# A change to a kernel

A Trainium2 kernel in raw Bass. Each change is traced through the code before it is run; then its result is given, and at the end why.

## The inputs

From the reference program:

~~~python
D_MODEL = 1024
BATCH = 1
SEQ = 256
DEPTH = 2
PL_DIM = 256
N_EVEN = (DEPTH + 1) // 2
N_ODD = DEPTH // 2
CONV_A_WIDTH = D_MODEL
CONV_A_KERNEL = 3
GDN_HEADS = 8
GDN_HEAD_DIM = 128
GDN_WIDTH = GDN_HEADS * GDN_HEAD_DIM
GDN_CONV_KERNEL = 4
GDN_CHUNK = 64
HGRN_HEAD_DIM = 128
HGRN_WIDTH = 2 * D_MODEL
HGRN_HEADS = HGRN_WIDTH // HGRN_HEAD_DIM
HGRN_CHUNK = 32
EVEN_IN = 4 * CONV_A_WIDTH + 4 * GDN_WIDTH + 2 * GDN_HEADS
EVEN_MIX = CONV_A_WIDTH + GDN_WIDTH
ODD_IN = 4 * HGRN_WIDTH
ODD_MIX = HGRN_WIDTH
DEEPNORM_ALPHA = (2.0 * DEPTH) ** 0.25
DEEPNORM_BETA = (8.0 * DEPTH) ** -0.25
NORM_EPS = 1e-5
N_MIXERS = 2
N_CONV_LAYERS = (DEPTH + 1) // 2
N_ATTN_LAYERS = DEPTH // 2
N_HEADS = 16
HEAD_DIM = D_MODEL // N_HEADS
MOBA_BLOCK = 256
MOBA_TOP_K = 3
Q_CHUNK = 64
CONV_WIDTH = 31
D_FF = 4 * D_MODEL
N_MOD = 6
EPS = 1e-6
_drawn_inputs = setup_inputs
def setup_inputs(seed=0):
    out = dict(first_inputs(seed))
    for name, value in second_inputs(seed + 1).items():
        if name != "x":
            out[name + "_2"] = value
    return out
def setup_inputs(seed=0):
    import zlib
    import numpy as np
    out = dict(_drawn_inputs(seed))
    spreads = {}
    factors = {'a_log': 2.769,
     'gdn_norm_g': 8.0,
     'lower_bounds': 8.0,
     'hgrn_norm_g': 8.0,
     'conv_b_in_2': 8.0,
     'conv_dw_b_2': 8.0,
     'conv_ln_g_2': 3.021,
     'conv_ln_b_2': 8.0,
     'conv_b_out_2': 8.0,
     'attn_q_norm_g_2': 8.0,
     'attn_k_norm_g_2': 8.0}
    for name, (base, spread) in spreads.items():
        noise = np.random.default_rng([zlib.crc32(name.encode()), seed]).standard_normal(out[name].shape)
        drawn = base * np.exp(spread * noise) if base else spread * noise
        out[name] = __import__('jax').numpy.asarray(drawn.astype(out[name].dtype))
    for name, factor in factors.items():
        out[name] = (out[name] * factor).astype(out[name].dtype)
    return out
~~~

## The kernel

This version passes the check below. Parts that the changes do not touch are left out, as marked.

~~~python
import numpy as np
import concourse.bass as bass
from concourse import mybir
from contextlib import ExitStack
T = 256
NR, NS = 3, 3
BW = 16448
ALPHA = 4.0 ** 0.25
NEG = -1.0e30
COLS = [("conv_a_w", 24), ("conv_b_w", 96), ("gdn_g", 1), ("lb", 32), ("hgrn_g", 1), ("ln_g", 16), ("ln_b", 16),
        ("ada_b", 96), ("mix_g", 16), ("mlp_g", 16), ("b_in", 16), ("dw", 248), ("dw_b", 8),
        ("cln_g", 8), ("cln_b", 8), ("b_out", 8), ("qn_g", 1), ("kn_g", 1), ("wbg", 128)]
# ... lines 13 to 25 left out
def constants():
# ... lines 27 to 35 left out
    lv = [((i // (2 * s) == j // (2 * s)) & ((i // s) % 2 == 1) & ((j // s) % 2 == 0)) for s in (1, 2, 4, 8, 16, 32, 64)]
    put("gm", np.concatenate(lv, 1).astype(np.float32))
    k = np.arange(256)[None, :]
    d0 = np.where(j >= i, -(j - i).astype(np.float32), np.float32(NEG))
    d1 = np.where(j + 128 >= k, -(j + 128 - k).astype(np.float32), np.float32(NEG))
    late = np.concatenate([i // 64 == j // 64, d0, d1], 1).astype(np.float32)
# ... lines 42 to 47 stand in the diff
class Signal:
    def __init__(self, name, sem, on=None):
        self.name, self.sem, self.on, self.n = name, sem, on, 0
    def tick(self, *point, on=None, by=1):
        self.n += by
        AT[self.name, point] = self.n
        if on or self.on:
            LATEST[on or self.on] = (self.sem, self.n)
        return self.sem
# ... lines 57 to 65 left out
    def tick(self, *point, on):
        LATEST[on] = self(*point)
        return self.sem
# ... lines 69 to 72 left out
        self.pe, self.ac, self.ve, self.gp = (Signal(name + e, new(name + e), e[1:]) for e in ("_pe", "_ac", "_ve", "_gp"))
class Names:
    pass
def schedule():
    units, slots, where, bank, ada_after = [], [], {}, {}, {}
    turn = [0, 3]
    def add(key, spec, banks=1, end=None):
        if spec is not None:
            where[key] = len(slots)
            slots.append((len(units), end or (key, 1)))
            units.append(spec)
        if banks:
            bank[key] = turn[0] % turn[1]
            turn[0] += 1
    for hp in range(4):
# ... lines 88 to 98 left out
    for i, (key, spec) in enumerate(fill):
# ... lines 100 to 103 left out
    turn[1] = 3
# ... lines 105 to 113 left out
    for hp in range(8):
# ... lines 115 to 124 left out
    def mlp(i):
        for g in range(5):
            if g < 4:
                for n in range(4 * g, 4 * g + 4):
                    add(("w1", i, n), ("mlp_w1", i, 0, 256 * n))
            if g:
# ... lines 131 to 139 stand in the diff
    return units, slots, where, bank, ada_after
def program(nc, xT, wst, wad, cols, rows, crow, pT, cst, late, out, plan):
    f32, fr, i32 = mybir.dt.float32, mybir.dt.float32r, mybir.dt.int32
    ALU, ACT, AX = mybir.AluOpType, mybir.ActivationFunctionType, mybir.AxisListType
    units, slots, where, bank_of, ada_after = schedule()
# ... lines 145 to 148 left out
    ada_unit = {u: n for n, u in ada_after.values()}
    slot_of_unit = {u: p for p, (u, _) in enumerate(slots)}
    ctx = ExitStack()
    with ctx:
# ... lines 153 to 160 left out
        XH = sb("XH", [128, 8, T], fr)
        XL = sb("XL", [128, 8, T], fr)
        YH = sb("YH", [128, 16, T], fr)
        YL = sb("YL", [128, 16, T], fr)
# ... lines 165 to 170 left out
        BIG = sb("BIG", [128, BW])
        RW = sb("RW", [8, 2, T])
        EP = sb("EP", [128, 4])
        PS = [ctx.enter_context(nc.psum_tensor(f"PS{i}", [128, 512], f32)) for i in range(8)]
        S = Names()
        S.raw = [Signal(f"raw{i}", new(f"raw{i}")) for i in range(NR)]
        S.x, S.inp, S.out = Signal("x", new("x")), Signal("inp", new("inp")), Signal("out", new("out"))
        S.p, S.late = [Signal(f"p{i}", new(f"p{i}")) for i in range(2)], Signal("late", new("late"))
        S.ad = [Signal(f"ad{i}", new(f"ad{i}")) for i in range(2)]
        S.mm = Signal("mm", new("mm"), "pe")
        S.hi, S.lo = Signal("hi", new("hi"), "ac"), Signal("lo", new("lo"), "ve")
        S.ah, S.al = Signal("ah", new("ah"), "ac"), Signal("al", new("al"), "ve")
        S.ada = Signal("ada", new("ada"), "ve")
        S.zero = Signal("zero", new("zero"), "gp")
        S.bank = [Bank(f"bank{i}", new(f"bank{i}")) for i in range(8)]
        S.gate, S.qkv, S.ca, S.l2, S.gdn, S.head, S.zb = (Stage(n, new) for n in ("gate", "qkv", "ca", "l2", "gdn", "head", "zb"))
        S.res, S.norm, S.pl, S.hg, S.mod, S.conv, S.mlp, S.att = (
            Stage(n, new) for n in ("res", "norm", "pl", "hg", "mod", "conv", "mlp", "att"))
# ... lines 189 to 194 left out
        def view(off, *shape):
            n = int(np.prod(shape))
            assert off + n <= BW, (off, shape)
            v = BIG[:, off:off + n]
            if len(shape) == 2:
                v = v.rearrange("p (a b) -> p a b", a=shape[0])
            return v
# ... lines 202 to 205 left out
        def two(b):
            return PS[b][:, :].rearrange("p (a b) -> p a b", a=2)
# ... lines 208 to 214 left out
        def own(name):
            return LATEST[name]
# ... lines 217 to 221 left out
        XHL, YHL, GHL = (XH, XL), (YH, YL), (YH[:, 8:16, :], YL[:, 8:16, :])
# ... lines 223 to 226 left out
        QKV = view(0, 24, T)
# ... lines 228 to 248 left out
        ATT = [view(4096 + 512 * i, 4, 128) for i in range(2)]
        AT2 = [view(5120 + 256 * i, 2, 128) for i in range(2)]
        HV = [view(5632 + 512 * i, 2, T) for i in range(2)]
        OH = [view(6656 + 512 * i, 2, T) for i in range(2)]
# ... lines 253 to 261 left out
        BG = SM[:, 0:8]
        DG = [view(10816 + NP * 128 * i, NP, 128) for i in range(2)]
# ... lines 264 to 273 stand in the diff
        def row(x, h):
            return cs("ident", h, 1, 8).broadcast_to([8, 128])
# ... lines 276 to 279 left out
        def half(pe, key, hl, k0, n, ready=None):
            p, b = where[key], bank_of[key]
            wh, wl = (w[p % NS][:, :].rearrange("p (k n) -> p k n", k=8) for w in (WH, WL))
            if n == 0:
                pe.wait_ge(*S.lo(p))
                vacate(pe, b, key)
            o = PS[b][:, n * T:(n + 1) * T]
            for k in range(8):
                if ready and n == 0:
                    ready(k)
                h, l = wh[:, k, n * 128:(n + 1) * 128], wl[:, k, n * 128:(n + 1) * 128]
                pe.matmul(o, h, hl[0][:, k0 + k, :], start=(k == 0), stop=False)
                pe.matmul(o, h, hl[1][:, k0 + k, :], start=False, stop=False)
                t = pe.matmul(o, l, hl[0][:, k0 + k, :], start=False, stop=(k == 7))
            t.then_inc(S.mm.tick(key, n), 1)
        def half_tok(pe, key, hl, n, ready=None):
            p, b = where[key], bank_of[key]
            wh, wl = (w[p % NS][:, :].rearrange("p (k n) -> p k n", k=8) for w in (WH, WL))
            if n == 0:
                pe.wait_ge(*S.lo(p))
                vacate(pe, b, key)
            o = PS[b][:, n * T:(n + 1) * T]
            for k in range(8):
                if ready and n == 0:
                    ready(k)
                h, l = (a[:, k, n * 128:(n + 1) * 128] for a in hl)
                pe.matmul(o, h, wh[:, k, :], start=(k == 0), stop=False)
                pe.matmul(o, h, wl[:, k, :], start=False, stop=False)
                t = pe.matmul(o, l, wh[:, k, :], start=False, stop=(k == 7))
            t.then_inc(S.mm.tick(key, n), 1)
        def product(pe, key, hl, k0, ready=None):
            half(pe, key, hl, k0, 0, ready)
            half(pe, key, hl, k0, 1)
        def ramp(pe, keys, hl, k0, ready):
# ... lines 314 to 316 left out
            for k in range(8):
                ready(k)
                for key in keys:
                    b = bank_of[key]
                    wh, wl = (w[where[key] % NS][:, :].rearrange("p (k n) -> p k n", k=8) for w in (WH, WL))
                    for n in range(2):
# ... lines 323 to 327 left out
                        if k == 7:
                            t.then_inc(S.mm.tick(key, n), 1)
        def split_hi(ac, p):
            if p < len(slots):
                u = slots[p][0]
                ac.wait_ge(*S.raw[u % NR](u))
                if p >= NS:
                    ac.wait_ge(*S.mm(*slots[p - NS][1]))
                ac.activation(WH[p % NS][:, :], RAW[u % NR][:, :], ACT.Copy).then_inc(S.hi.tick(p), 1)
# ... lines 337 to 354 left out
        def evicted(key):
            return S.bank[bank_of[key]](key)
        def frees(key):
            return S.bank[bank_of[key]]
# ... lines 359 to 367 left out
        def sync_program(sp):
# ... lines 369 to 378 left out
            for n in range(4):
                sp.wait_ge(*evicted(("w2", 1, 3, n)))
# ... lines 381 to 444 left out
        def pe_group(pe, g):
# ... lines 446 to 449 left out
            for w in range(2):
                yield
                sq = view(6144 + 4096 * g + 2048 * w, 4, T)
# ... lines 453 to 563 left out
        def pe_variance(pe, L):
            vacate(pe, 6, "var", L)
            for n in range(4):
# ... lines 567 to 569 left out
                t.then_inc(S.norm.pe.tick("sq", L, n), 1)
        def pe_pl(pe, i, ns):
            p = where["pl", i]
            wh, wl = (w[p % NS][:, :].rearrange("p (k n) -> p k n", k=2) for w in (WH, WL))
            if ns[0] == 0:
                pe.wait_ge(*S.lo(p))
                pe.wait_ge(*S.al("pt", i))
            for n in ns:
# ... lines 578 to 585 left out
                t.then_inc(S.mm.tick("pl", i, n), 1)
# ... lines 587 to 611 left out
        BL = {lv: 3 + (lv + 1) % 3 for lv in range(-1, 8)}
# ... lines 613 to 633 left out
        def pe_hg_proj(pe, hp):
            if hp == 0:
                ramp(pe, [("q", 0), ("f", 0)], XHL, 0, lambda k: pe.wait_ge(*S.al("x1", k // 2)))
# ... lines 637 to 643 left out
        def pe_out_odd(pe):
            for n in range(4):
                for m in range(2):
                    half(pe, ("oc", n), YHL, 0, m, (lambda k: pe.wait_ge(*S.al("hy", k // 2))) if n == 0 else None)
# ... lines 648 to 668 left out
        def pe_taps(pe, j):
            u, b = U[j % 2], 3 + j % 2
            pe.wait_ge(*S.conv.ac("dg", j))
            pe.wait_ge(*evicted(("glu", j)))
# ... lines 673 to 676 left out
        def pe_mlp(pe, i, L):
            for g in range(5):
                if g < 4:
                    if g == 0:
                        ramp(pe, [("w1", i, 0), ("w1", i, 1)], XHL, 0, lambda k: pe.wait_ge(*S.al(L, k)))
                    for n in range(4 * g if g else 2, 4 * g + 4):
                        product(pe, ("w1", i, n), XHL, 0)
                if g:
# ... lines 685 to 692 stand in the diff
                pe.wait_ge(*S.late("in"))
            for m in range(0, 4, 2):
                b = 3 + m // 2
                vacate(pe, b, "sum", n)
                for i in range(2):
                    t = pe.matmul(PS[b][:, i * T:(i + 1) * T], ones64, sq[:, m + i, :], start=True, stop=True)
                t.then_inc(S.att.pe.tick("sum", n, m), 1)
# ... lines 700 to 702 left out
            def scores(p):
                for hh in range(2):
                    c = 4 * n + p % 2
                    q, k = AQ[64 * hh:64 * hh + 64, c, :], AQ[64 * hh:64 * hh + 64, c + 2, :]
# ... lines 707 to 720 stand in the diff
                    hc = slice(64 * (2 * p + hh), 64 * (2 * p + hh) + 64)
                    o = PS[7][64 * hh:64 * hh + 64, :]
                    pe.matmul(o[:, 0:128], AV2[:, 0, hc], pt[:, hh, 0:128], start=True, stop=True)
# ... lines 724 to 738 stand in the diff
                    bg.remove(x)
        def tensor_program(pe):
            for n in range(12):
                product(pe, ("qkv", n % 3, n // 3), XHL, 0, (lambda k: pe.wait_ge(*S.al("x", k))) if n == 0 else None)
# ... lines 743 to 757 left out
            ramp(pe, [("glu", 0), ("glu", 1)], XHL, 0, lambda k: pe.wait_ge(*S.al("r0", k)))
            half(pe, ("glu", 2), XHL, 0, 0)
            pe_taps(pe, 0)
            half(pe, ("glu", 2), XHL, 0, 1)
            pe_taps(pe, 1)
            for j in range(3, 8):
                product(pe, ("glu", j), XHL, 0)
# ... lines 765 to 768 left out
            ramp(pe, [("co", 0), ("co", 1)], XHL, 0, lambda k: pe.wait_ge(*S.al("cln", k)))
            for n in range(2, 4):
                product(pe, ("co", n), XHL, 0)
# ... lines 772 to 788 stand in the diff
            for n in range(2, 4):
                product(pe, ("ao", n), YHL, 0)
            pe_sum(pe, "r3")
            pe_mlp(pe, 1, "r3")
        def after(ac, key):
            split_hi(ac, where[key] + NS)
# ... lines 795 to 799 left out
        def ac_qkv(ac, n):
            hp, w, i = n // 3, n % 3, n % 2
            key = ("qkv", w, hp)
            b = bank_of[key]
            ac.wait_ge(*S.mm(key, 1))
# ... lines 805 to 829 left out
        def ac_fill(ac):
            for key in FILL:
# ... lines 832 to 834 left out
                if key[0] == "a1":
                    ac.wait_ge(*S.mm(key, 1))
                    if j:
                        ac.wait_ge(*evicted(("a1", j - 1)))
                    ac.activation(HS[:, 0, :], two(b)[:, 0, :], ACT.Copy).then_inc(S.ca.ac.tick("h", j), 1)
                if key[0] == "a2":
                    ac.wait_ge(*S.ca.ve("ya", j))
                    ac.activation(ZA[:, j % 2, :], two(b)[:, 1, :], ACT.Copy).then_inc(S.bank[b].tick(key, on="ac"), 1)
                    if j % 2:
# ... lines 844 to 846 left out
                        ac.activation(YH[:, j - 1:j + 1, :], YA, ACT.Copy).then_inc(S.ah.tick("ya", j // 2), 1)
                if key[0] == "zb":
                    ac.wait_ge(*S.mm(key, 1))
                    ac.activation(ZB[j], two(b), ACT.Silu).then_inc(S.bank[b].tick(key, on="ac"), 1)
                after(ac, key)
                if key[0] == "zb" and j % 2:
                    for n in (j - 1, j):
                        ac.wait_ge(*S.zb.ve(n))
                        ac.activation(YH[:, 8 + 2 * n:10 + 2 * n, :], ZB[n], ACT.Copy).then_inc(S.ah.tick("zb", n), 1)
        def ac_group(ac, g):
# ... lines 857 to 860 left out
            for w in range(2):
                j = w * 8 + 4 * g
                base = 6144 + 4096 * g + 2048 * w
                sq, rs = view(base, 4, T), view(base + 1024, 4, T)
                ac.wait_ge(*S.qkv.ac("silu", 11))
                ac.activation(sq, QKV[:, j:j + 4, :], ACT.Square).then_inc(S.l2.ac.tick("sq", g, w), 1)
                yield
                for i in range(2):
                    ac.wait_ge(*S.l2.pe(g, w, i))
                    ac.activation(rs[:, 2 * i:2 * i + 2, :], two(GB[g][i]), ACT.Ln, bias=EPS6).then_inc(S.bank[GB[g][i]].tick("l2", g, w, on="ac"), 1)
# ... lines 871 to 875 left out
                t.then_inc(S.l2.ac.tick("rs", g, w), 1)
                yield
            for c in range(2):
# ... lines 879 to 886 left out
                if c == 0:
                    ac.wait_ge(*S.gdn.pe("kv", g))
                    ac.activation(QD, grp(b1), ACT.Copy).then_inc(S.bank[b1].tick("v", g, c, on="ac"), 1)
                for s in range(1, LEVELS):
                    yield
                    if s > 1:
                        ac.wait_ge(*S.gdn.pe("yy", g, c, s))
                        ac.activation(YY, grp(b2), ACT.Copy).then_inc(S.bank[b2].tick("yy", g, c, s, on="ac"), 1)
                    ac.wait_ge(*S.gdn.pe("m", g, c, s))
                    ac.activation(PP, grp(b0), ACT.Copy).then_inc(S.bank[b0].tick("pp", g, c, s, on="ac"), 1)
# ... lines 897 to 899 left out
                ac.activation(UU, grp(b0), ACT.Copy).then_inc(S.bank[b0].tick("uu", g, c, on="ac"), 1)
# ... lines 901 to 949 left out
        def ac_layer_end(ac, i):
# ... lines 951 to 958 left out
            ac.wait_ge(*S.mm(("ob", 3) if i == 0 else ("od", 3), 1))
# ... lines 960 to 966 left out
            def sigmoid(n):
                key = ("gate", i, n)
                ac.wait_ge(*S.mm(key, 1))
                if n >= 2:
                    ac.wait_ge(*S.res.ve("gate", i, n - 2))
                ac.activation(SG[n % 2], two(bank_of[key]), ACT.Sigmoid).then_inc(frees(key).tick(key, on="ac"), 1)
            def onward(n):
                ac.wait_ge(*S.res.ve("gate", i, n))
                if i == 0:
                    ac.activation(XH[:, 2 * n:2 * n + 2, :], X[:, 2 * n:2 * n + 2, :], ACT.Copy).then_inc(S.ah.tick("x1", n), 1)
# ... lines 977 to 993 left out
        def ac_hg_proj(ac, hp):
            i = hp % 2
            for w in ("q", "f", "v", "z"):
# ... lines 997 to 1000 left out
                ac.wait_ge(*S.mm(key, 1))
# ... lines 1002 to 1026 left out
        def ac_attend(ac, hp):
# ... lines 1028 to 1033 left out
            ac.activation(HSQ, two(6), ACT.Square).then_inc(S.bank[6].tick("o", hp, on="ac"), 1)
        def ac_hg_norm(ac, hp):
# ... lines 1036 to 1039 left out
            ac.activation(HR, two(7), ACT.Ln, scale=1.0 / 128, bias=EPS5).then_inc(S.bank[7].tick("hn", hp, on="ac"), 1)
            ac.wait_ge(*own("ac"))
            ac.activation(HR, HR, ACT.Exp, scale=-0.5).then_inc(S.hg.ac.tick("rs", hp), 1)
        def ac_hg_y(ac, hp):
            ac.wait_ge(*S.hg.ve("y", hp))
            ac.activation(YH[:, 2 * hp:2 * hp + 2, :], OH[hp % 2], ACT.Copy).then_inc(S.ah.tick("hy", hp), 1)
        def ac_level_out(ac, hp, lv):
            b, at = BL[lv], ATT[hp % 2]
# ... lines 1048 to 1055 left out
            if lv == 6:
                t = ac.activation(at[0:64, :, 64:128], half_[0:64, :, :], ACT.Copy)
            if lv == 7:
                t = ac.activation(AT2[hp % 2], grp(b)[:, 0:2, :], ACT.Copy)
            t.then_inc(S.bank[b].tick("lv", hp, lv, on="ac"), 1)
        def ac_hgrn(ac):
            for _ in ac_hg_proj(ac, 0):
                pass
            for hp in range(8):
                nxt = ac_hg_proj(ac, hp + 1) if hp < 7 else ac_out_odd(ac)
                for lv in range(-1, 8):
                    if lv >= 0:
                        ac_level_out(ac, hp, lv - 1)
                    if lv < (7 if hp < 7 else 5):
                        next(nxt)
                    if hp and lv == -1:
# ... lines 1072 to 1078 stand in the diff
                    next(nxt, None)
            ac_attend(ac, 7)
            next(nxt)
# ... lines 1082 to 1085 left out
            for n in range(4):
                after(ac, ("od", n))
# ... lines 1088 to 1091 left out
        def ac_diagonals(ac, j):
            for q in range(NP):
                t = ac.activation(DG[j % 2][:, q, :], cs("ident"), ACT.Copy, scale=col("dw", 31 * j + NV + q))
            t.then_inc(S.conv.ac.tick("dg", j), 1)
        def ac_conv(ac):
            for j in range(8):
                key = ("glu", j)
                ac.wait_ge(*S.mm(key, 1))
                if j >= 2:
                    ac.wait_ge(*evicted(("glu", j - 2)))
                ac.activation(SGC[j % 2], two(bank_of[key])[:, 1, :], ACT.Sigmoid, bias=col("b_in", 8 + j)).then_inc(S.conv.ac.tick("sg", j), 1)
# ... lines 1103 to 1109 left out
            for k in range(8):
# ... lines 1111 to 1113 left out
                ac.activation(XH[:, k, :], CO[:, k, :], ACT.Copy).then_inc(S.ah.tick("cln", k), 1)
        def ac_gated(ac, key, n, L):
            if L:
                if n == 3:
                    ac.preload_act_table_set(OPEN)
                ac.wait_ge(*evicted(key))
                ac_square(ac, L, n, X)
        def ac_mlp(ac, i, Lnext):
            for g in range(5):
                if g < 4:
                    for n in range(4 * g, 4 * g + 4):
                        key, o, r = ("w1", i, n), 8 * (g % 2) + 2 * (n % 4), RL[n % 2]
                        after(ac, key)
                        ac.wait_ge(*S.mm(key, 1))
                        if n >= 2:
                            ac.wait_ge(*S.al("h", i, n - 2))
                        ac.activation(r, two(bank_of[key]), ACT.Relu).then_inc(frees(key).tick(key, on="ac"), 1)
                        if g >= 2 and n % 4 == 0:
                            ac.wait_ge(*S.mm(("w2", i, g - 2, 3), 1))
                        ac.wait_ge(*S.mlp.ve("r2", i, n))
                        ac.activation(YH[:, o:o + 2, :], r, ACT.Copy).then_inc(S.ah.tick("h", i, n), 1)
                if g:
                    for n in range(4):
                        key = ("w2", i, g - 1, n)
                        if g < 4 or n < 3:
# ... lines 1139 to 1157 stand in the diff
                ac.activation(rs[:, m:m + 2, :], two(b), ACT.Ln, scale=1.0 / 64, bias=EPS6).then_inc(S.bank[b].tick("sum", n, on="ac"), 1)
            yield
            ac.wait_ge(*S.bank[4]("sum", n))
            ac.activation(rs, rs, ACT.Exp, scale=-0.5).then_inc(S.att.ac.tick("rs", n), 1)
            yield
            yield
            def rest(p):
                sc = SCB[p % 2]
                mx, rsum = (MXS[p % 2][:, a:a + 4].rearrange("p (h q) -> p h q", h=2) for a in (0, 4))
                ac.wait_ge(*S.att.ve("mx", p))
                for hh in range(2):
                    ac.activation(sc[:, hh, 0:128], sc[:, hh, 0:128], ACT.Exp, bias=mx[:, hh, 0:1], scale=0.125, accum_out=rsum[:, hh, 0:1])
# ... lines 1170 to 1192 stand in the diff
                ac.activation(XH[:, k, :], X[:, k, :], ACT.Copy).then_inc(S.ah.tick("x", k), 1)
            for p in range(NS):
# ... lines 1195 to 1216 left out
            after(ac, ("gate", 1, 3))
            ac_conv(ac)
            after(ac, ("co", 0))
            ac_gated(ac, ("co", 0), 0, "r1")
            ac_gated(ac, ("co", 1), 1, "r1")
            after(ac, ("co", 1))
            ac_gated(ac, ("co", 2), 2, "r1")
            after(ac, ("co", 2))
            ac_gated(ac, ("co", 3), 3, "r1")
            ac_rms_mod(ac, "r1", mod(0, 3))
            after(ac, ("co", 3))
# ... lines 1228 to 1244 stand in the diff
            ac_gated(ac, ("ao", 0), 0, "r3")
            ac_gated(ac, ("ao", 1), 1, "r3")
            after(ac, ("ao", 1))
            ac_gated(ac, ("ao", 2), 2, "r3")
            after(ac, ("ao", 2))
            ac_gated(ac, ("ao", 3), 3, "r3")
            ac_rms_mod(ac, "r3", mod(1, 3))
            after(ac, ("ao", 3))
            ac_mlp(ac, 1, None)
        def then(ve, key):
            split_lo(ve, where[key] + NS)
# ... lines 1256 to 1290 left out
        def ve_qkv(ve, n):
            hp, w, i = n // 3, n % 3, n % 2
            key = ("qkv", w, hp)
            ve.wait_ge(*evicted(key))
# ... lines 1295 to 1303 left out
        def ve_fill(ve):
            owed = ("qkv", 2, 3)
            for key in FILL:
# ... lines 1307 to 1310 left out
                owed = key
                yield
                if key[0] == "a1":
# ... lines 1314 to 1318 left out
                    ve.tensor_tensor(CH[:, 0, 4:260], two(b)[:, 1, :], HS[:, 0, :], ALU.mult).then_inc(S.bank[b].tick(key, on="ve"), 1)
# ... lines 1320 to 1326 left out
                if key[0] == "a2":
                    ve.wait_ge(*S.mm(key, 1))
# ... lines 1329 to 1331 left out
                    ve.tensor_tensor(YA[:, j % 2, :], two(b)[:, 0, :], AA[:, 0, :], ALU.mult).then_inc(S.ca.ve.tick("ya", j), 1)
# ... lines 1333 to 1343 left out
        def ve_residual(ve, key, first):
            n = key[1]
            x = X[:, 2 * n:2 * n + 2, :]
            ve.wait_ge(*S.mm(key, 1))
# ... lines 1348 to 1351 left out
            t.then_inc(frees(key).tick(key, on="ve"), 1)
        def ve_sum_pairs(ve, L, n, src, prev):
            ve.wait_ge(*own("ve"))
            if n == 1:
                ve.tensor_tensor(ACC, prev, src, ALU.add).then_inc(S.norm.ve.tick("acc", L, n), 1)
            if n > 1:
                ve.tensor_tensor(ACC, ACC, src, ALU.add).then_inc(S.norm.ve.tick("acc", L, n), 1)
# ... lines 1359 to 1363 left out
        def ve_group(ve, g):
# ... lines 1365 to 1368 left out
            for w in range(2):
                j = w * 8 + 4 * g
                src, rs = QKV[:, j:j + 4, :], view(6144 + 4096 * g + 2048 * w + 1024, 4, T)
# ... lines 1372 to 1449 left out
        def ve_scaled(ve, L, gain, src, lo):
            ve.wait_ge(*S.norm.ac("rstd", L))
            ve.wait_ge(*own("ve"))
            for k in range(9):
                if k < 8:
                    stt(ve, XC[:, k, :], src[:, k, :], gain(k), NRS, ALU.mult, ALU.mult).then_inc(S.norm.ve.tick("v", L, k), 1)
# ... lines 1456 to 1462 left out
        def ve_layer_end(ve, i):
            L = f"ln{i}"
            ve.wait_ge(*S.ah("pt", i))
            ve.tensor_tensor(YL[:, 0:2, :], PTB, YH[:, 0:2, :].bitcast(f32), ALU.subtract).then_inc(S.al.tick("pt", i), 1)
# ... lines 1467 to 1471 left out
            for n in range(4):
                key, sg, x = ("gate", i, n), SG[n % 2], X[:, 2 * n:2 * n + 2, :]
                ve.wait_ge(*evicted(key))
# ... lines 1475 to 1489 left out
        def ve_hg_proj(ve, hp):
# ... lines 1491 to 1498 left out
            ve.wait_ge(*evicted(("f", hp)))
# ... lines 1500 to 1545 left out
        def ve_level_out(ve, hp, lv):
            if lv >= 5:
                return
            b, at = BL[lv], ATT[hp % 2]
            if lv < 0:
                ve.wait_ge(*S.hg.gp("at", hp))
                t = ve.copy_predicated(at, bm(cs("ident").bitcast(i32), 4), grp(b))
            else:
# ... lines 1554 to 1558 left out
                to = at.rearrange("p m (b i s) -> p m b i s", i=2, s=w)[:, :, :, 1, :]
# ... lines 1560 to 1562 left out
        def ve_hg_y(ve, hp):
            o = OH[hp % 2]
            ve.wait_ge(*S.hg.ac("rs", hp))
            stt(ve, o, o, col("hgrn_g"), HR, ALU.mult, ALU.mult).then_inc(S.hg.ve.tick("n", hp), 1)
# ... lines 1567 to 1574 stand in the diff
            for _ in ve_hg_proj(ve, 0):
                pass
            for hp in range(8):
                nxt = ve_hg_proj(ve, hp + 1) if hp < 7 else ve_out_odd(ve)
                for lv in range(-1, 8):
                    ve_level(ve, hp, lv)
                    if lv >= 0:
# ... lines 1582 to 1597 stand in the diff
                ve_residual(ve, ("od", m), False)
                ve_mean_pairs(ve, "ln1", m, X)
                if m == 1:
                    then(ve, ("od", 0))
                    then(ve, ("od", 1))
                if m == 2:
                    then(ve, ("od", 2))
        def ve_mods(ve, i):
# ... lines 1606 to 1612 left out
            if i == 0:
                ve.wait_ge(*own("ve"))
                ve.tensor_tensor(BG, col("b_out", 0, 8), mod(0, 2), ALU.mult).then_inc(S.mod.ve.tick("bg"), 1)
# ... lines 1616 to 1622 left out
        def ve_conv(ve):
            for j in range(8):
# ... lines 1625 to 1631 left out
                stt(ve, u[:, 30:286], two(bank_of[key])[:, 0, :], col("b_in", j), SGC[j % 2], ALU.add, ALU.mult).then_inc(frees(key).tick(key, on="ve"), 1)
# ... lines 1633 to 1640 left out
                ve.tensor_tensor(CO[:, j, :], CO[:, j, :], c2, ALU.add).then_inc(S.conv.ve.tick(j, "sum"), 1)
# ... lines 1642 to 1650 left out
        def ve_gated(ve, key, i, q, n, L):
            ve.wait_ge(*S.mm(key, 1))
# ... lines 1653 to 1655 left out
            t.then_inc(frees(key).tick(key, on="ve"), 1)
            if L:
                ve_square_pairs(ve, L, n)
        def ve_mlp(ve, i, Lnext):
            a = SIDE_ADA
            for g in range(5):
                if i == 0 and g == 4:
                    ve_mods(ve, 1)
                if g < 4:
                    for n in range(4 * g, 4 * g + 4):
                        key, o, r = ("w1", i, n), 8 * (g % 2) + 2 * (n % 4), RL[n % 2]
                        ve.wait_ge(*evicted(key))
# ... lines 1668 to 1674 left out
                        then(ve, key)
                if g:
                    for n in range(4):
                        key = ("w2", i, g - 1, n)
                        ve_gated(ve, key, i, 5, n, Lnext if g == 4 else None)
                        if i == 0 and n % 2 and a < 48:
                            side_ada(ve, a)
# ... lines 1682 to 1689 stand in the diff
            ve.wait_ge(*S.att.ac("rs", n))
            for m, nm in ((0, "qn_g"), (2, "kn_g")):
                t = stt(ve, src[:, m:m + 2, :], src[:, m:m + 2, :], col(nm), rs[:, m:m + 2, :], ALU.mult, ALU.mult)
            t.then_inc(S.att.ve.tick("n", n), 1)
            yield
            def scores(p):
                sc, mx = SCB[p % 2], MXS[p % 2][:, 0:4].rearrange("p (h q) -> p h q", h=2)
                if p == 0:
                    ve.wait_ge(*S.late("in"))
                if p >= 2:
                    ve.wait_ge(*S.att.pe("tr", p - 2, 1))
                for hh in range(2):
                    slope = float(2.0 ** (-0.5 * (2 * p + hh + 1)))
                    ve.wait_ge(*S.att.pe("s", p, hh))
                    stt(ve, sc[:, hh, :], dist, slope * 8.0, PS[3 + hh][:, 0:384], ALU.mult, ALU.add).then_inc(S.bank[3 + hh].tick("s", p, on="ve"), 1)
                ve.wait_ge(*own("ve"))
                ve.tensor_reduce(mx[:, :, 0], sc[:, :, 0:128], AX.X, ALU.max)
                ve.tensor_reduce(mx[:, :, 1], sc[:, :, 128:384], AX.X, ALU.max).then_inc(S.att.ve.tick("m", p), 1)
                ve.wait_ge(*own("ve"))
                ve.tensor_scalar(MXS[p % 2][:, 0:4], MXS[p % 2][:, 0:4], -0.125, None, ALU.mult).then_inc(S.att.ve.tick("mx", p), 1)
            def rest(p):
                sc, rsum = SCB[p % 2], MXS[p % 2][:, 4:8].rearrange("p (h q) -> p h q", h=2)
                ve.wait_ge(*S.att.ac("ex", p))
                ve.reciprocal(MXS[p % 2][:, 4:8], MXS[p % 2][:, 4:8]).then_inc(S.att.ve.tick("rc", p), 1)
# ... lines 1714 to 1732 stand in the diff
                ve.tensor_tensor(XL[:, k, :], X[:, k, :], XH[:, k, :].bitcast(f32), ALU.subtract).then_inc(S.al.tick("x", k), 1)
            for p in range(NS):
                split_lo(ve, p)
            for n in range(12):
# ... lines 1737 to 1741 left out
                if n < 11:
                    then(ve, ("qkv", n % 3, n // 3))
# ... lines 1744 to 1748 left out
            for n in range(4):
# ... lines 1750 to 1754 left out
                if n == 2:
                    then(ve, ("ob", 2))
# ... lines 1757 to 1760 left out
            then(ve, ("gate", 1, 3))
            ve_conv(ve)
            for n in range(4):
                ve_gated(ve, ("co", n), 0, 2, n, "r1")
                if n == 1:
                    then(ve, ("co", 0))
                    then(ve, ("co", 1))
            then(ve, ("co", 2))
            ve_rms_mod(ve, "r1", mod(0, 4), mod(0, 3))
            then(ve, ("co", 3))
# ... lines 1771 to 1786 stand in the diff
            for n in range(4):
                ve_gated(ve, ("ao", n), 1, 2, n, "r3")
                if n == 1:
                    then(ve, ("ao", 0))
                    then(ve, ("ao", 1))
            then(ve, ("ao", 2))
            ve_rms_mod(ve, "r3", mod(1, 4), mod(1, 3))
            then(ve, ("ao", 3))
# ... lines 1795 to 1874 left out
~~~

## The check

Each version is built for the chip and then run in the instruction-level simulator with its race detector on. The run must end, and the outputs must be finite and agree with the reference within bounds. A version can fail by a data race, a semaphore race, a deadlock, NaN or inf, wrong values, a read of memory that it has not written, or a refusal by the build. The simulator fills memory that was never written with NaN and refuses most reads of bytes that still belong to an earlier tile. The race detector takes semaphore waits and drains, with what follows from them, as order. Queue order serves between TensorE's matmuls and transposes, except in the row-tile case below; on another engine it does not order a compute instruction's write after an earlier compute instruction's read, whatever the distance. It also counts as data races, when nothing orders them, two engines on one PSUM bank and 32-partition quadrant, reads included; two matmuls from different row tiles of one tiling mode into one bank and quadrant; and two Pool instructions in which different Q7 cores both read or both write the same 16 partitions, the cores being counted from each operand's start partition. A wait on an engine's compute instruction covers its earlier compute instructions. Most reads of SBUF or PSUM bytes last written under another tensor's name are refused, padding included.

## Change 1, to the kernel above

~~~diff
--- before.py
+++ after.py
@@ -42,6 +42,7 @@
     return f, late
 LEVELS = 7
 STREAM_ADA = 18
+QK = [(w, n) for n in range(4) for w in range(2)]
 SIDE_ADA = 34
 AT = {}
 LATEST = {}
@@ -131,9 +132,8 @@
                 for n in range(4):
                     add(("w2", i, g - 1, n), ("mlp_w2", i, 8 * (g - 1), 256 * n))
     mlp(0)
-    for n in range(4):
-        for w in range(3):
-            add(("at", w, n), ("attn_w_qkv", 0, 0, 1024 * w + 256 * n))
+    for w, n in QK + [(2, n) for n in range(4)]:
+        add(("at", w, n), ("attn_w_qkv", 0, 0, 1024 * w + 256 * n))
     for n in range(4):
         add(("ao", n), ("attn_w_o", 0, 0, 256 * n))
     mlp(1)
@@ -264,10 +264,10 @@
         RL = [view(7168 + 512 * j, 2, T) for j in range(2)]
         AQ = view(4096, 16, T)
         AV2 = view(8192, 2, 1024)
-        NB = [(view(10240 + 2048 * i, 4, T), view(11264 + 2048 * i, 4, T)) for i in range(2)]
+        NSQ, NRT = view(10240, 4, T), view(11264, 4, T)
         ones64, dist = LATE[:, 0:128], LATE[:, 128:512]
         SCB = [view(768 * i, 2, 384) for i in range(2)]
-        PTA = [view(1536 + 768 * i, 2, 384) for i in range(2)]
+        PTA = [view((1536, 2304, 3072, 12288, 13056, 13824)[i], 2, 384) for i in range(6)]
         MXS = [SM[:, 200 + 8 * i:208 + 8 * i] for i in range(2)]
         def mod(i, q):
             return MOD[:, 48 * i + 8 * q:48 * i + 8 * q + 8]
@@ -685,8 +685,8 @@
                     for n in range(4):
                         product(pe, ("w2", i, g - 1, n), YHL, 8 * ((g - 1) % 2),
                                 (lambda k: pe.wait_ge(*S.al("h", i, 4 * (g - 1) + k // 2))) if n == 0 else None)
-        def pe_att(pe, n):
-            sq = NB[n % 2][0]
+        def pe_att(pe, n, done):
+            sq = NSQ
             yield
             pe.wait_ge(*S.att.ac("sq", n))
             if n == 0:
@@ -707,14 +707,30 @@
                     vacate(pe, 3 + hh, "s", p)
                     pe.matmul(PS[3 + hh][:, 0:128], q[:, 0:128], k[:, 0:128], start=True, stop=True)
                     pe.matmul(PS[3 + hh][:, 128:384], q[:, 128:256], k, start=True, stop=True).then_inc(S.att.pe.tick("s", p, hh), 1)
-            def values(p):
-                sc, pt = SCB[p % 2], PTA[p % 2]
+            def turn(p):
+                sc = SCB[p % 2]
                 pe.wait_ge(*S.att.ve("sc", p))
                 for hh in range(2):
                     vacate(pe, 5 + hh, "pt", p)
                     for q in range(3):
                         t = tr(pe, PS[5 + hh][:, blk(q)], sc[:, hh, blk(q)])
                     t.then_inc(S.att.pe.tick("tr", p, hh), 1)
+                done.add(p)
+            pe.wait_ge(*S.att.ve("n", n))
+            scores(2 * n)
+            yield
+            yield
+            scores(2 * n + 1)
+            turn(2 * n)
+            yield
+            yield
+            turn(2 * n + 1)
+        def pe_values(pe, n, done):
+            for p in (2 * n, 2 * n + 1):
+                while p not in done:
+                    yield
+                pt = PTA[p % 6]
+                pe.wait_ge(*evicted(("at", 2, n)))
                 pe.wait_ge(*S.bank[6]("pt", p))
                 vacate(pe, 7, "y", p)
                 for hh in range(2):
@@ -724,15 +740,7 @@
                     pe.matmul(o[:, 128:256], AV2[:, 0, hc], pt[:, hh, 128:256], start=True, stop=False)
                     t = pe.matmul(o[:, 128:256], AV2[:, 1, hc], pt[:, hh, 256:384], start=False, stop=True)
                 t.then_inc(S.att.pe.tick("pv", p), 1)
-            pe.wait_ge(*S.att.ve("n", n))
-            scores(2 * n)
-            yield
-            yield
-            scores(2 * n + 1)
-            values(2 * n)
-            yield
-            yield
-            values(2 * n + 1)
+                yield
         def run_steps(bg):
             for x in list(bg):
                 if next(x, "end") == "end":
@@ -772,17 +780,20 @@
             pe_sum(pe, "r1")
             pe_mlp(pe, 0, "r1")
             pe_sum(pe, "r2")
-            bg = []
+            bg, done = [], set()
             ramp(pe, [("at", 0, 0), ("at", 1, 0)], XHL, 0, lambda k: pe.wait_ge(*S.al("r2", k)))
+            bg.append(pe_att(pe, 0, done))
+            for w, n in QK[2:]:
+                for m in range(2):
+                    half(pe, ("at", w, n), XHL, 0, m)
+                    run_steps(bg)
+                if w:
+                    bg.append(pe_att(pe, n, done))
             for n in range(4):
-                for w in range(0 if n else 2, 3):
-                    for m in range(2):
-                        if w == 2:
-                            half_tok(pe, ("at", w, n), XHL, m)
-                        else:
-                            half(pe, ("at", w, n), XHL, 0, m)
-                        run_steps(bg)
-                bg.append(pe_att(pe, n))
+                for m in range(2):
+                    half_tok(pe, ("at", 2, n), XHL, m)
+                    run_steps(bg)
+                bg.append(pe_values(pe, n, done))
             while bg:
                 run_steps(bg)
             ramp(pe, [("ao", 0), ("ao", 1)], YHL, 0, lambda k: pe.wait_ge(*S.bank[7]("y", k)))
@@ -1072,7 +1083,7 @@
                         ac_attend(ac, hp - 1)
                     if hp and lv == 1:
                         ac_hg_norm(ac, hp - 1)
-                    if hp and lv == 2:
+                    if hp and lv == 3:
                         ac_hg_y(ac, hp - 1)
                 ac_level_out(ac, hp, 7)
                 if hp < 7:
@@ -1139,19 +1150,19 @@
                             after(ac, key)
                         if g == 4:
                             ac_gated(ac, key, n, Lnext)
-        def ac_att(ac, n):
-            sq, rs = NB[n % 2]
+        def ac_att(ac, n, done):
+            sq, rs = NSQ, NRT
             src = AQ[:, 4 * n:4 * n + 4, :]
             ac.wait_ge(*evicted(("at", 1, n)))
             if n == 0:
                 ac.wait_ge(*S.ada(47))
-            if n >= 2:
-                ac.wait_ge(*S.att.pe("sum", n - 2, 2))
+            if n:
+                ac.wait_ge(*S.att.pe("sum", n - 1, 2))
             ac.activation(sq, src, ACT.Square).then_inc(S.att.ac.tick("sq", n), 1)
             yield
             ac.preload_act_table_set(OPEN)
-            if n >= 2:
-                ac.wait_ge(*S.att.ve("n", n - 2))
+            if n:
+                ac.wait_ge(*S.att.ve("n", n - 1))
             for m in range(0, 4, 2):
                 b = 3 + m // 2
                 ac.wait_ge(*S.att.pe("sum", n, m))
@@ -1170,23 +1181,28 @@
                     t = ac.activation(sc[:, hh, 128:384], sc[:, hh, 128:384], ACT.Exp, bias=mx[:, hh, 1:2], scale=0.125,
                                       accum_out=rsum[:, hh, 1:2])
                 t.then_inc(S.att.ac.tick("ex", p), 1)
-            def values(p):
-                pt = PTA[p % 2]
+            def turn(p):
                 for hh in range(2):
                     ac.wait_ge(*S.att.pe("tr", p, hh))
-                    if p >= 2 and hh == 0:
-                        ac.wait_ge(*S.att.pe("pv", p - 2))
-                    ac.activation(pt[:, hh, :], PS[5 + hh][:, 0:384], ACT.Copy).then_inc(S.bank[5 + hh].tick("pt", p, on="ac"), 1)
+                    if p >= 6 and hh == 0:
+                        ac.wait_ge(*S.att.pe("pv", p - 6))
+                    ac.activation(PTA[p % 6][:, hh, :], PS[5 + hh][:, 0:384], ACT.Copy).then_inc(S.bank[5 + hh].tick("pt", p, on="ac"), 1)
+                done.add(p)
+            yield
+            rest(2 * n)
+            yield
+            turn(2 * n)
+            yield
+            rest(2 * n + 1)
+            yield
+            turn(2 * n + 1)
+        def ac_values(ac, n, done):
+            for p in (2 * n, 2 * n + 1):
+                while p not in done:
+                    yield
                 ac.wait_ge(*S.att.pe("pv", p))
                 ac.activation(YH[:, p, :], PS[7][:, 0:T], ACT.Copy).then_inc(S.ah.tick("at", p), 1)
-            yield
-            rest(2 * n)
-            yield
-            values(2 * n)
-            yield
-            rest(2 * n + 1)
-            yield
-            values(2 * n + 1)
+                yield
         def scalar_program(ac):
             ac.wait_ge(*S.x("all"))
             for k in range(8):
@@ -1228,17 +1244,17 @@
             ac_mlp(ac, 0, "r2")
             ac_rms_mod(ac, "r2", mod(1, 0))
             after(ac, ("w2", 0, 3, 3))
-            bg = []
-            for n in range(4):
-                for w in range(3):
-                    key = ("at", w, n)
-                    run_steps(bg)
-                    run_steps(bg)
-                    after(ac, key)
-                    ac.wait_ge(*S.mm(key, 1))
-                    o = AV2[:, :, 256 * n:256 * n + 256] if w == 2 else AQ[:, 4 * n + 2 * w:4 * n + 2 * w + 2, :]
-                    ac.activation(o, two(bank_of[key]), ACT.Copy).then_inc(frees(key).tick(key, on="ac"), 1)
-                bg.append(ac_att(ac, n))
+            bg, done = [], set()
+            for w, n in QK + [(2, n) for n in range(4)]:
+                key = ("at", w, n)
+                run_steps(bg)
+                run_steps(bg)
+                after(ac, key)
+                ac.wait_ge(*S.mm(key, 1))
+                o = AV2[:, :, 256 * n:256 * n + 256] if w == 2 else AQ[:, 4 * n + 2 * w:4 * n + 2 * w + 2, :]
+                ac.activation(o, two(bank_of[key]), ACT.Copy).then_inc(frees(key).tick(key, on="ac"), 1)
+                if w:
+                    bg.append((ac_att if w == 1 else ac_values)(ac, n, done))
             while bg:
                 run_steps(bg)
             after(ac, ("ao", 0))
@@ -1567,8 +1583,9 @@
             ve.wait_ge(*own("ve"))
             ve.wait_ge(*evicted(("z", hp)))
             ve.tensor_tensor(o, o, HZ[hp % 2], ALU.mult).then_inc(S.hg.ve.tick("y", hp), 1)
+        def ve_hg_low(ve, hp):
+            o = OH[hp % 2]
             ve.wait_ge(*S.ah("hy", hp))
-            ve.wait_ge(*own("ve"))
             ve.tensor_tensor(YL[:, 2 * hp:2 * hp + 2, :], o, YH[:, 2 * hp:2 * hp + 2, :].bitcast(f32), ALU.subtract).then_inc(S.al.tick("hy", hp), 1)
         def ve_hgrn(ve):
             n = STREAM_ADA
@@ -1582,16 +1599,19 @@
                         ve_level_out(ve, hp, lv - 1)
                     if lv < (7 if hp < 7 else 5):
                         next(nxt)
-                        if lv in ((3, 5) if hp < 7 else (1, 3)):
+                        if lv in ((1, 5) if hp < 7 else (1, 4)):
                             side_ada(ve, n)
                             n += 1
-                    if hp and lv == 2:
+                    if hp and lv == 3:
                         ve_hg_y(ve, hp - 1)
+                    if hp and lv == 4:
+                        ve_hg_low(ve, hp - 1)
                 if hp < 7:
                     next(nxt, None)
             next(nxt)
             ve_mods(ve, 0)
             ve_hg_y(ve, 7)
+            ve_hg_low(ve, 7)
             next(nxt)
             next(nxt, None)
             for m in range(4):
@@ -1682,8 +1702,8 @@
                             a += 1
                         if i or g < 4 or n < 3:
                             then(ve, key)
-        def ve_att(ve, n):
-            rs, src = NB[n % 2][1], AQ[:, 4 * n:4 * n + 4, :]
+        def ve_att(ve, n, done):
+            rs, src = NRT, AQ[:, 4 * n:4 * n + 4, :]
             yield
             yield
             yield
@@ -1714,19 +1734,23 @@
                 ve.wait_ge(*own("ve"))
                 ve.tensor_tensor(sc[:, :, 0:128], sc[:, :, 0:128], bc(rsum[:, :, 0], 128), ALU.mult)
                 ve.tensor_tensor(sc[:, :, 128:384], sc[:, :, 128:384], bc(rsum[:, :, 1], 256), ALU.mult).then_inc(S.att.ve.tick("sc", p), 1)
-            def values(p):
+            scores(2 * n)
+            yield
+            rest(2 * n)
+            yield
+            scores(2 * n + 1)
+            done.add(2 * n)
+            yield
+            rest(2 * n + 1)
+            yield
+            done.add(2 * n + 1)
+        def ve_values(ve, n, done):
+            for p in (2 * n, 2 * n + 1):
+                while p not in done:
+                    yield
                 ve.wait_ge(*S.ah("at", p))
                 ve.tensor_tensor(YL[:, p, :], PS[7][:, 0:T], YH[:, p, :].bitcast(f32), ALU.subtract).then_inc(S.bank[7].tick("y", p, on="ve"), 1)
-            scores(2 * n)
-            yield
-            rest(2 * n)
-            yield
-            scores(2 * n + 1)
-            values(2 * n)
-            yield
-            rest(2 * n + 1)
-            yield
-            values(2 * n + 1)
+                yield
         def vector_program(ve):
             for k in range(8):
                 ve.wait_ge(*S.ah("x", k))
@@ -1771,16 +1795,15 @@
             ve_mlp(ve, 0, "r2")
             ve_rms_mod(ve, "r2", mod(1, 1), mod(1, 0))
             then(ve, ("w2", 0, 3, 3))
-            bg = []
-            owed = None
-            for n in range(4):
-                for w in range(3):
-                    run_steps(bg)
-                    if owed:
-                        then(ve, owed)
-                    owed = ("at", w, n)
-                    run_steps(bg)
-                bg.append(ve_att(ve, n))
+            bg, done, owed = [], set(), None
+            for w, n in QK + [(2, n) for n in range(4)]:
+                run_steps(bg)
+                if owed:
+                    then(ve, owed)
+                owed = ("at", w, n)
+                run_steps(bg)
+                if w:
+                    bg.append((ve_att if w == 1 else ve_values)(ve, n, done))
             then(ve, owed)
             while bg:
                 run_steps(bg)
~~~

### Trace

1. The diff, hunk by hunk.
- `QK` lists (w, n) for q and k; `schedule()` puts the eight q/k units before the four v units.
- Views: `NB` pair becomes single `NSQ`, `NRT`; `PTA` grows from 2 to 6 views.
- `pe_att`: `values` splits into `turn` (banks 5, 6) and a generator `pe_values` (bank 7), gated by `done`.
- PE main loop: eight q/k keys, then four v keys.
- HGRN on ACT: `ac_hg_y` moves from level 2 to 3.
- `ac_att`: n-2 waits become n-1; `PTA[p % 6]` with wait `pv(p - 6)`; `ac_values` is new.
- HGRN on VE: `ve_hg_low` split out, one `own("ve")` wait removed; `hg_y` at 3, low at 4; `side_ada` levels move.
- `ve_att`/`ve_values` and the ACT and VE main loops follow the same split.

2. Schedule. Twelve `at` keys remain, numbered 0..11: (0,0),(1,0),(0,1),...,(1,3),(2,0)..(2,3). Banks rotate by three, so key i reuses key i-3's bank and weight slot. `split_hi` for i+3 runs in `after(key i)`, and `then(key i)` does the low part. The prologue `after(("w2",0,3,3))` supplies slot 2. Every loop visits keys in this order, so `where[key] + NS` still matches.

3. Views, in fp32 columns. `SCB` is 0..1536. `PTA[0..2]` is 1536..3840, below `AQ` at 4096..8192. `AV2` is 8192..10240, `NSQ` 10240..11264, `NRT` 11264..12288, `PTA[3..5]` 12288..14592, under `BW` 16448. No overlap inside attention. Columns 3072..3840 and 14336..14592 are new to it. Could an earlier tenant still be live there? The first ACT write follows `att.pe("tr",0,0)`, itself behind `al("r2",k)` and ACT's `S.ada(47)` wait. Any tenant used in forming r2 is behind that chain. The left-out view list cannot be checked further. All are slices of `BIG`, so no tensor-name change arises.

4. PE order, counting `run_steps` calls t. Key 2 gives t1, t2; key 3 t3, t4; and so on; v0 gives t13, t14. `pe_att(n)` enters at t = 4n+1, with sums at 4n+2. The lines between sum and `scores` are left out; taking three yields, scores(2n) falls at 4n+5, scores(2n+1) and turn(2n) at 4n+7, turn(2n+1) at 4n+9. `pe_values(0)` first runs at t15, and values(p) falls at t15+p, up to values(7) at t22. turn(6) is at t19 and turn(7) at t21, so `done` holds 6 and 7 in time.

5. ACT order. Two `run_steps` precede each copy. `ac_att(n)` starts at T = 4n+1: square, Ln at 4n+2, Exp at 4n+3, rest(2n) at 4n+6, turn(2n) at 4n+7, rest(2n+1) at 4n+8, turn(2n+1) at 4n+9. `ac_values` gives value p at T15+p. VE: "n" at 4n+4, scores(2n) at 4n+5, rest at 4n+6, scores(2n+1) at 4n+7, rest at 4n+8, values at T15+p.

6. Can these wait in a ring? First trips: ACT T2 waits `sum(0)` at PE t2, which needs only keys up to 2. ACT T6 waits `mx(0)`, VE T5, which waits PE t5 after key 4's first half; key 4's bank was freed by key 1's copy and its slot filled by `after`/`then` of key 1. ACT T7 waits `tr(0)` at PE t7 after key 5's first half, freed by key 2. PE t7 needs `sc(0)` from VE T6, which needs `ex(0)` from ACT T6. No ring.

7. Middle trip: att1's sum at t6 goes into bank 3 between s(0) at t5 and s(1) at t7. Its `vacate` waits VE's s(0) at T5; ACT Ln(1) at T6 waits `att.ve("n",0)`, VE T4. PE t7 vacates bank 3 on that Ln. At t9 turn(1) needs `sc(1)` from VE T8, which needs ACT T8, which needs VE T7. VE T9 scores(2) waits `tr(0,1)` at t7. Each arrow points to an earlier position or, from VE T8 to ACT T8, to the same one.

8. Last trips: PE t15 values(0) waits `evicted(("at",2,0))`; ACT copied key 8 after T14. ACT T15 waits `pv(0)`, VE T15 waits `ah("at",0)`, and PE t16 vacates bank 7 on y(0). ACT T19 turn(6) waits `pv(0)` at t15; ACT T21 turn(7) waits `pv(1)` at t16. At T21 all engines run att3's tail before values(6). Values run 0..7 on every engine, so bank 7's order agrees.

9. Is six-deep `PTA` race free? p = 0..5 write fresh views; p = 6 and 7 wait `pv(0)`, `pv(1)`, the readers. PE reads after `S.bank[6]("pt", p)`, and this ACT tick follows bank 5's tick, so both halves are covered. V columns `64*(2p+hh)` for p = 2n, 2n+1 lie in 256n..256n+255, the key waited for.

10. Single `NSQ`: square(n) waits `att.pe("sum", n - 1, 2)`, the last reader. `NRT`: Ln(n) waits `att.ve("n", n - 1)`, whose two `stt` were the readers. ACT's own earlier Exp is behind that VE tick. These close on the changed `if n:` lines.

11. Bank 7 has two readers. ACT copies after `pv(p)`; VE subtracts after `ah("at", p)`, which is ACT's completion; the next PE write waits VE's tick. Banks 5 and 6 have ACT alone. V copies into `AV2` no longer precede scores, but only values read `AV2`, with its explicit wait.

12. HGRN: `ve_hg_low` lost `own("ve")`. It reads `o`, written by VE itself. The Trainium skill's VectorE page says the DRAIN does not make a same-engine read-after-write safe, so a wait is needed. `ah("hy", hp)` comes from an ACT copy that waited `hg.ve("y", hp)`, the completion of that write. The order follows transitively.

13. Level moves: ACT at level 3 waits VE's y, issued at VE level 3 after `rs` from ACT level 1; VE's low part at 4 waits ACT's level 3. For hp = 7 the loop advances `nxt` below 5, and both calls still run. `HZ` of parity hp-1 is rewritten by the projection for hp+1 during this iteration. A wait for "y" on ACT ahead of `ac_hg_norm` at level 1 would close a ring. Four keys over nine `next` calls place z, the last, after level 7 on ACT; the wait lines are left out. `OH` is next written an iteration later or more.

14. `side_ada` still runs twice per hp, 18 to 33, one now two levels earlier and the other one later on the last hp. The loads that `side_ada` waits for are left out.

15. Weighing: no printed line opens a race or ring. The riskiest new access is ACT's write of `PTA[0]` for p = 6, closed by the wait on `att.pe("pv", p - 6)`. The remaining risk is the hidden HGRN waits and the loads of step 14. The forecast is a pass.

Verdict before the run: it passes the check (chance of passing: 83 in 100).

### Result

The version passed the check. It also gave the right result on a Trainium2 chip.

## Why change 1 passed

A near version failed with a data race:

~~~text
RaceCondition: Single-core race (core 0)
READ(BIG) without proper synchronization with prior op WRITE(BIG) which is Activation instruction #772, but this READ is only synchronized with Activation instructions through #770.
Prior Instruction I-2195 : ACT Activation wait:S[s_mm]>=290 out=[dt.float32@BIG_set+8192:[[16448, 128], [1024, 2], [1, 256]]] in=[dt.float32@PS1_set:[[512, 128], [1, 512]], 0, 1, 0] func=ActivationFunctionType.Copy  update:S[s_bank1]++1
[cut]
~~~

From that version to this one:

~~~diff
--- before.py
+++ after.py
@@ -731,4 +731,5 @@
                     yield
                 pt = PTA[p % 6]
+                pe.wait_ge(*evicted(("at", 2, n)))
                 pe.wait_ge(*S.bank[6]("pt", p))
                 vacate(pe, 7, "y", p)
@@ -1083,5 +1084,5 @@
                     if hp and lv == 1:
                         ac_hg_norm(ac, hp - 1)
-                    if hp and lv == 2:
+                    if hp and lv == 3:
                         ac_hg_y(ac, hp - 1)
                 ac_level_out(ac, hp, 7)
@@ -1583,6 +1584,7 @@
             ve.wait_ge(*evicted(("z", hp)))
             ve.tensor_tensor(o, o, HZ[hp % 2], ALU.mult).then_inc(S.hg.ve.tick("y", hp), 1)
+        def ve_hg_low(ve, hp):
+            o = OH[hp % 2]
             ve.wait_ge(*S.ah("hy", hp))
-            ve.wait_ge(*own("ve"))
             ve.tensor_tensor(YL[:, 2 * hp:2 * hp + 2, :], o, YH[:, 2 * hp:2 * hp + 2, :].bitcast(f32), ALU.subtract).then_inc(S.al.tick("hy", hp), 1)
         def ve_hgrn(ve):
@@ -1598,9 +1600,11 @@
                     if lv < (7 if hp < 7 else 5):
                         next(nxt)
-                        if lv in ((3, 5) if hp < 7 else (1, 3)):
+                        if lv in ((1, 5) if hp < 7 else (1, 4)):
                             side_ada(ve, n)
                             n += 1
-                    if hp and lv == 2:
+                    if hp and lv == 3:
                         ve_hg_y(ve, hp - 1)
+                    if hp and lv == 4:
+                        ve_hg_low(ve, hp - 1)
                 if hp < 7:
                     next(nxt, None)
@@ -1608,4 +1612,5 @@
             ve_mods(ve, 0)
             ve_hg_y(ve, 7)
+            ve_hg_low(ve, 7)
             next(nxt)
             next(nxt, None)
~~~

The weak place is `AV2`. Before the change, ACT copied v(n) and only then appended `ac_att(ac, n)`. Its square therefore followed the copy, and `pe.wait_ge(*S.att.ac("sq", n))` covered the copy, since a wait on an engine's compute instruction covers its earlier compute instructions. The reorder appends `ac_att` after the k copy, so `sq` no longer covers v, and `pt` covers it only for p = 7, whose copy at T21 follows the v(3) copy after T20. At t15 PE runs `pe_values(0)`. The ACT work it has waited for by then dates from T14 or before, while ACT copies key 8, `("at", 2, 0)`, after T14.

The line that restores the order is `pe.wait_ge(*evicted(("at", 2, n)))`. The near version lacks it. Its message names the ACT write to BIG+8192, shape [1024, 2], [1, 256], from PS1: the `AV2` copy for n = 0. The read was ordered only through ACT #770, while the copy is #772. The reader is not printed, but is likely the first `AV2` matmul of `pe_values`.

The rule comes from the check's text and the message. The Trainium skill's overview agrees that engines run in parallel and synchronize only through semaphores. The HGRN differences have no tie to this message.

The trace in hindsight. Steps 4, 5, 8, 9 and 11 decide it: t15 against the copy after T14, and the `AV2` read "with its explicit wait". Step 15 names `PTA[0]` as riskiest; the near run shows that the `AV2` read was the fragile one, and the trace had it closed without saying which cover was lost. Step 4's three yields, step 13's place of z and `OH` lifetime, step 14's loads and step 3's earlier tenants rested on left-out lines. The pass settles these doubts for the simulator, and the chip run gave the right result.

To carry over. When a reorder lets a consumer's old waits refer to work issued before the producer's copy, list each buffer the consumer reads and find a wait that covers its latest write; here `AV2` needed its own wait once the v copy moved behind the squares.
